# A change to a kernel

A Trainium2 kernel in raw Bass. Each change is traced through the code before it is run; then its result is given, and at the end why.

## The inputs

From the reference program:

~~~python
D_MODEL = 1024
BATCH = 1
SEQ = 512
DEPTH = 2
DEC_BATCH = 1
DEC_SEQ = 64
PAST_LEN = 1024
CHUNK = 64
N_PREV_CHUNKS = 8
N_BAND = N_PREV_CHUNKS + 1
BAND_ROWS = N_PREV_CHUNKS * CHUNK
D_MIX = D_MODEL
HEADS_A = 8
HEAD_DIM_A = 64
WIDTH_A = HEADS_A * HEAD_DIM_A
HEADS_R = 4
HEAD_DIM_R = 128
WIDTH_R = HEADS_R * HEAD_DIM_R
N_PROJ = 3 * WIDTH_A + 4 * WIDTH_R
REL_CLIP = 2 * CHUNK
D_FF = -(-8 * D_MODEL // (3 * 256)) * 256
ROPE_BASE = 10000.0
RMS_EPS = 1e-6
GN_EPS = 1e-5
NEG_INF = -1e30
kernel_name = "hybrid_band_attn_retention_stream_step"
_drawn_inputs = setup_inputs
def setup_inputs(seed: int = 0) -> dict:
    key = jax.random.key(seed)
    ks = jax.random.split(key, 16)
    a_rows = min(BAND_ROWS, PAST_LEN)
    nrm = lambda k, shape, s: jax.random.normal(k, shape, jnp.float32) * s
    return {
        "x_prompt": nrm(ks[0], (BATCH, SEQ, D_MODEL), 1.0),
        "x_sample": nrm(ks[1], (DEC_BATCH, DEC_SEQ, D_MODEL), 1.0),
        "cache_a_k": nrm(ks[2], (DEPTH, DEC_BATCH, a_rows, HEADS_A, HEAD_DIM_A), 1.0),
        "cache_a_v": nrm(ks[3], (DEPTH, DEC_BATCH, a_rows, HEADS_A, HEAD_DIM_A), 1.0),
        "state_ret": nrm(ks[4], (DEPTH, DEC_BATCH, HEADS_R, HEAD_DIM_R, HEAD_DIM_R), 0.5),
        "norm_mix": 1.0 + nrm(ks[5], (DEPTH, D_MODEL), 0.02),
        "w_in": nrm(ks[6], (DEPTH, D_MODEL, N_PROJ), D_MODEL ** -0.5),
        "q_norm": 1.0 + nrm(ks[7], (DEPTH, HEAD_DIM_A), 0.02),
        "k_norm": 1.0 + nrm(ks[8], (DEPTH, HEAD_DIM_A), 0.02),
        "rel_table": nrm(ks[9], (DEPTH, HEADS_A, 2 * REL_CLIP + 1), 0.1),
        "ret_norm": 1.0 + nrm(ks[10], (DEPTH, WIDTH_R), 0.02),
        "w_out": nrm(ks[11], (DEPTH, D_MIX, D_MODEL), D_MIX ** -0.5),
        "norm_ffn": 1.0 + nrm(ks[12], (DEPTH, D_MODEL), 0.02),
        "w_gate": nrm(ks[13], (DEPTH, D_MODEL, D_FF), D_MODEL ** -0.5),
        "w_up": nrm(ks[14], (DEPTH, D_MODEL, D_FF), D_MODEL ** -0.5),
        "w_down": nrm(ks[15], (DEPTH, D_FF, D_MODEL), D_FF ** -0.5),
    }
def setup_inputs(seed=0):
    import zlib
    import numpy as np
    out = dict(_drawn_inputs(seed))
    spreads = {}
    factors = {'q_norm': 8.0,
     'k_norm': 2.693,
     'rel_table': 4.834,
     'ret_norm': 4.476,
     'norm_ffn': 2.759,
     'cache_a_k': 8.0,
     'cache_a_v': 8.0}
    for name, (base, spread) in spreads.items():
        noise = np.random.default_rng([zlib.crc32(name.encode()), seed]).standard_normal(out[name].shape)
        drawn = base * np.exp(spread * noise) if base else spread * noise
        out[name] = __import__('jax').numpy.asarray(drawn.astype(out[name].dtype))
    for name, factor in factors.items():
        out[name] = (out[name] * factor).astype(out[name].dtype)
    return out
~~~

## The kernel

This version passes the check below. Parts that the changes do not touch are left out, as marked.

~~~python
import concourse.bass as bass
from concourse import mybir
from contextlib import ExitStack
F32 = mybir.dt.float32
F32R = mybir.dt.float32r
ALU = mybir.AluOpType
ACT = mybir.ActivationFunctionType
P = 128
DEPTH = 2
D = 1024
KD = D // P
SEQ, DEC = 512, 64
TOK = SEQ + DEC
HALF = TOK // 2
QT = SEQ // P
TT = QT + 1
HA, DA = 8, 64
HR, DR = 4, 128
WA, WR = HA * DA, HR * DR
CHUNK = 64
# ... lines 21 to 28 left out
RING = 2
STRIP = 5 * P
LINE = STRIP + P - 1
GAINS = 2 * KD + 2 + WR // P
EV = RING + KD
RMS_EPS, GN_EPS = 1e-6, 1e-5
MASKED = 1e30
C_ID = 0
# ... lines 37 to 39 left out
C_KDEC = C_QDEC + HR * DEC
# ... lines 41 to 43 left out
C_EPS = C_ONE + 1
# ... lines 45 to 47 left out
def tok(t):
    return slice(t * P, t * P + rows(t))
def rows(t):
    return P if t < QT else DEC
def backwards(ap, n):
    dims = [list(d) for d in ap.ap]
    step, count = dims[-1]
    assert count == n
    dims[-1] = [-step, n]
    return bass.AP(tensor=ap.tensor, offset=ap.offset + step * (n - 1), ap=dims)
def build(nc, x_prompt, x_sample, cache_k, cache_v, state_in, norm_mix, w_in, q_norm, k_norm, rel_table,
# ... lines 59 to 61 left out
    with ctx:
        ROW = TOK * 4
        base = (nc.sbuf_base + 31) // 32 * 32
        A_X = base
        A_MIX = A_X + KD * ROW
# ... lines 67 to 73 stand in the diff
        x = place("x", [P, KD, TOK], F32, A_X)
        mix = place("mix", [P, KD, 2, TOK], F32R, A_MIX)
        qk = place("qk", [P, 2 * WA // P, TOK], F32, A_SH)
# ... lines 77 to 82 stand in the diff
        A_T = A_SH + 24 * ROW
# ... lines 84 to 96 stand in the diff
        gate = qk[:, 4:8, :]
        kd_tok = place("kd_tok", [P, RING, TT, P], F32, A_SH)
        st_tmp = place("st_tmp", [P, 2, DR], F32, A_SH + 5120)
        st_swap = place("st_swap", [P, 2, DR], F32, A_SH + 6144)
        st_out = place("st_out", [P, RING, 2, DR], F32, A_SH + 7168)
        stage = place("stage", [P, TT, D], F32, A_SH)
# ... lines 103 to 106 left out
        w_raw = place("w_raw", [P, RING, FT, P], F32, A_W)
        w_hi = place("w_hi", [P, RING, FT, P], F32R, A_W + RING * UNIT)
        w_lo = place("w_lo", [P, RING, FT, P], F32R, A_W + 2 * RING * UNIT)
        def sb(name, shape, dt=F32):
            return ctx.enter_context(nc.sbuf_tensor(name, shape, dt))
        cst = sb("cst", [P, C_ALL])
# ... lines 113 to 132 stand in the diff
        gni = sb("gni", [P, TT])
        ps = ctx.enter_context(nc.psum_tensor("ps", [P, 8, 512], F32))
        def sem(name):
            return ctx.enter_context(nc.semaphore(name))
        raw_loaded = [sem(f"raw_loaded{s}") for s in range(RING)]
        hi_done, lo_done, w_used, evacuated = sem("hi_done"), sem("lo_done"), sem("w_used"), sem("evacuated")
        ident_in, const_in, gains_in, gains_ps, gains_set, gain_cur = (sem(n) for n in (
# ... lines 140 to 147 left out
        rope_rows = sem("rope_rows")
        qk_sq_hi, qk_sq_lo = sem("qk_sq_hi"), sem("qk_sq_lo")
        qk_stat, qk_root, qk_inv, qk_hi, qk_lo, qk_bcast, qk_normed = (sem(n) for n in (
            "qk_stat", "qk_root", "qk_inv", "qk_hi", "qk_lo", "qk_bcast", "qk_normed"))
        ret_ready, tok_ps, tok_evac, g_silu = (sem(n) for n in ("ret_ready", "tok_ps", "tok_evac", "g_silu"))
        ka_out, va_out = sem("ka_out"), sem("va_out")
        strip_loaded = [sem(f"strip_loaded{s}") for s in range(RING)]
        strip_masked = sem("strip_masked")
# ... lines 156 to 165 stand in the diff
            "kd_ps", "kd_evac", "r_ps", "decayed", "sv_done", "qd_ready"))
        bn_parts, bn_done, gn_root, gn_inv, gn_normed, or_ps, or_done, or_hi, or_lo = (sem(n) for n in (
            "bn_parts", "bn_done", "gn_root", "gn_inv", "gn_normed", "or_ps", "or_done", "or_hi", "or_lo"))
        st_ps, st_sum, st_swapped, st_done = (sem(n) for n in ("st_ps", "st_sum", "st_swapped", "st_done"))
        st_stored = [sem(f"st_stored{s}") for s in range(RING)]
        gate_silu, act_f, act_hi, act_lo = (sem(n) for n in ("gate_silu", "act_f", "act_hi", "act_lo"))
        passed = {e.engine: sem(f"passed_{i}") for i, e in enumerate((nc.gpsimd, nc.scalar, nc.vector, nc.tensor))}
        y_ps, y_out = sem("y_ps"), sem("y_out")
        y_copied = [sem(f"y_copied{i}") for i in range(2)]
        block = ctx.enter_context(nc.Block())
        ident = cst[:, C_ID:C_ID + P]
# ... lines 177 to 179 left out
        def halves(ap):
            return ap.rearrange("p (a b) -> p a b", a=2)
        def head_rows(h):
            return slice(DA * (h % 2), DA * (h % 2) + DA)
        def x_count(l, which):
            return U_LAYER * l + (RING if which == 0 else U_IN + EV)
        def wait_apart(eng, *waits):
            for semaphore, count in waits:
                eng.wait_ge(semaphore, count)
            eng.sem_inc(passed[eng.engine], 1)
# ... lines 190 to 218 stand in the diff
        def _(sp):
            sp.dma_start(cst[:, C_ID:C_ID + P], const[:, C_ID:C_ID + P]).then_inc(ident_in, 16)
            for s in range(2):
                c = slice(D // 2 * s, D // 2 * s + D // 2)
# ... lines 223 to 262 left out
            sp.wait_ge(ka_out, 32 * DEPTH)
            sp.wait_ge(va_out, 32 * DEPTH)
            for s in range(RING):
                sp.wait_ge(st_stored[s], 2 * 16 * HR // RING * DEPTH)
        @block.gpsimd
        def _(pool):
            pool.dma_start(work[0:DEPTH * HA, 2, 0:2 * REL + 1], rel_table.rearrange("l h r -> (l h) r")).then_inc(rel_in, 16)
            pool.wait_ge(line_made, 1)
# ... lines 271 to 288 stand in the diff
                    if p:
                        wait_apart(pool, (kct_ps, HA // 2 * l + p))
# ... lines 291 to 324 stand in the diff
                    wait_apart(pool, (st_done, HR * l + h + 1))
                    for i, dst in enumerate((ns_prompt, ns_sample)):
                        pool.dma_start(dst[l, 0, h], st_out[:, h % RING, i, :]).then_inc(st_stored[h % RING], 16)
        @block.scalar
        def _(eng):
# ... lines 330 to 363 left out
            with eng.Fori(0, DEPTH) as l:
# ... lines 365 to 377 left out
                for n in range(8):
# ... lines 379 to 382 left out
                    nc.scalar.activation(sq_hi[:, n, :], qk[:, n, :], ACT.Square).then_inc(qk_sq_hi, 1)
# ... lines 384 to 387 left out
                nc.scalar.activation(qk_root_col[:, 0:SEQ], ps[0:16, 6, :], ACT.Sqrt, scale=1.0 / DA,
                                     bias=cst[0:16, C_EPS:C_EPS + 1])
                nc.scalar.activation(qk_root_col[:, SEQ:TOK], ps[0:16, 7, 0:DEC], ACT.Sqrt, scale=1.0 / DA,
# ... lines 391 to 397 stand in the diff
                    if i % 2 == 0:
                        unit_hi(FIRST_HALF + i // 2 + 1)
# ... lines 400 to 405 stand in the diff
                    tok_copy(l, 1, vr, t)
                def cache_keys(p):
# ... lines 408 to 452 stand in the diff
                    nc.scalar.activation(mix[:, p, 0, :], q_rev[:, p, :], ACT.Copy).then_inc(ot_hi, 1)
                def ret_keys(h):
# ... lines 455 to 457 left out
                    for t in range(TT):
                        bank, c = (0, P * t) if t < QT else (1, 0)
                        last = nc.scalar.activation(kd_tok[0:rows(t), h % 2, t, :], ps[0:rows(t), bank, c:c + P], ACT.Copy,
                                                    scale=cst[0:rows(t), C_KDEC + HR * t + h:C_KDEC + HR * t + h + 1])
# ... lines 462 to 543 left out
        def _(dve):
# ... lines 545 to 596 left out
            with dve.Fori(0, DEPTH) as l:
# ... lines 598 to 610 left out
                for n in range(2):
# ... lines 612 to 618 stand in the diff
                last.then_inc(rope_rows, 1)
# ... lines 620 to 638 left out
                def half_unit(i):
                    n, half = FIRST_HALF + i // 2, i % 2
                    c = slice(HALF * half, HALF * half + HALF)
                    bank = ps[:, half_bank(i), 0:HALF]
                    if half == 0:
                        dve.wait_ge(half_ps, UNITS_H * l + n - FIRST_HALF + 1)
                    else:
                        projected(U_LAYER * l + n)
                    out = evacuated if half else half_out
                    if n < FIRST_HALF + 8:
                        if i >= 2:
                            dve.wait_ge(ret_ready, 16 * l + i - 1)
                        dst, H = qk_ret[:, n - FIRST_HALF, c], P // 2
                        nc.vector.tensor_tensor(dst, bank, rcos[:, c], ALU.mult)
                        nc.vector.tensor_tensor(vt[0:H, 0, c], bank[H:P, :], rsin[H:P, c], ALU.mult)
                        nc.vector.tensor_tensor(vt[H:P, 0, c], bank[0:H, :], rsin[0:H, c], ALU.mult).then_inc(out, 1)
                        dve.wait_ge(*(out, U_LAYER * l + n + EV + 1) if half else (out, UNITS_H * l + n - FIRST_HALF + 1))
                        nc.vector.tensor_tensor(dst, dst, vt[:, 0, c], ALU.add).then_inc(ret_ready, 1)
                    else:
                        j = n - FIRST_HALF - 8
                        if i == 16 + half:
                            dve.wait_ge(ret_ready, 16 * l + 16)
                        dst = vt[:, j, c] if j < 4 else gate[:, j - 4, c]
                        nc.vector.tensor_tensor(dst, bank, row_f[:, c], ALU.mult).then_inc(out, 1)
                    if half == 0:
                        unit_lo(n + 1)
                def qk_normalise(i):
# ... lines 666 to 669 left out
                    if j < 4:
# ... lines 671 to 673 left out
                        dst = backwards(q_rev[:, j, SEQ:TOK], DEC)
                    else:
                        nc.vector.scalar_tensor_tensor(src[0], src[0], g, ps[:, b, :], ALU.mult, ALU.mult)
                        dst = src[1]
                    nc.vector.scalar_tensor_tensor(dst, src[1], g, ps[:, b + 1, 0:DEC], ALU.mult, ALU.mult).then_inc(qk_normed, 1)
                dve.wait_ge(rope_rows, l + 1)
                for i in range(PRE):
                    if i == 0:
                        dve.wait_ge(tok_ps, 3 * TT * l + TT)
                    half_unit(i)
# ... lines 684 to 738 stand in the diff
                    c = SEQ - w if t < QT else SEQ - P
# ... lines 740 to 785 left out
                def states(h):
                    H = P // 2
# ... lines 788 to 898 left out
        def _(pe):
# ... lines 900 to 907 left out
            def unit(n, slot, nk, src, ready=None, bank=None, midway=None):
# ... lines 909 to 912 left out
                for k in range(nk):
# ... lines 914 to 916 left out
                        midway()
# ... lines 918 to 924 stand in the diff
                                            start=True, stop=True)
                last.then_inc(rms_stat, 1)
            def rms_spread(l, which):
                pe.wait_ge(rms_inv, 2 * l + which + 1)
                for t in range(TT):
                    r = rows(t)
                    dst = ps[:, 7, tok(t)] if t < QT else ps[:, 6, P:P + DEC]
# ... lines 932 to 962 left out
            with pe.Fori(0, DEPTH) as l:
# ... lines 964 to 989 left out
                def half_unit(i):
                    n, half = FIRST_HALF + i // 2, i % 2
                    if half == 0:
                        pe.wait_ge(lo_done, U_LAYER * l + n + RING + 1)
                    if i < 2:
                        pe.wait_ge(evacuated, U_LAYER * l + n - 2 + EV + 1)
                    elif half == 0:
                        pe.wait_ge(half_out, UNITS_H * l + n - FIRST_HALF)
                    else:
                        pe.wait_ge(evacuated, U_LAYER * l + n - 1 + EV + 1)
                    for k in range(KD):
                        for j, (w, part) in enumerate(PASSES):
                            last = nc.tensor.matmul(ps[:, half_bank(i), 0:HALF], w[:, n % 2, k, :],
                                                    mix[:, k, part, HALF * half:HALF * half + HALF],
                                                    start=k == 0 and j == 0, stop=k == KD - 1 and j == 2)
                    last.then_inc(w_used if half else half_ps, 1)
# ... lines 1006 to 1015 left out
                for i in range(PRE):
# ... lines 1017 to 1021 left out
                    elif i <= 4:
                        if i == 1:
                            pe.wait_ge(qk_lo, l + 1)
                            pe.wait_ge(tok_evac, 3 * TT * l + TT)
                        spread_roots(2 * i - 2)
                        spread_roots(2 * i - 1)
# ... lines 1028 to 1135 stand in the diff
                    if h:
                        pe.wait_ge(st_sum, HR * l + h)
                    for t in range(TT):
                        dst = ps[:, 0, tok(t)] if t < QT else ps[0:DEC, 1, 0:P]
                        last = nc.tensor.transpose(dst, qk_ret[:, 4 + h, tok(t)], ident)
# ... lines 1141 to 1184 left out
                def ret_out(h):
                    pe.wait_ge(gn_normed, HR * l + h + 1)
                    pe.wait_ge(st_sum, HR * l + h + 1)
                    for t in range(TT):
                        r = rows(t)
                        dst = ps[:, 0, tok(t)] if t < QT else ps[:, 1, 0:DEC]
                        last = nc.tensor.transpose(dst, o_tok[0:r, h % 2, t, :], ident[0:r, 0:r])
                    last.then_inc(or_ps, 1)
                pe.wait_ge(ret_ready, 16 * l + 16)
# ... lines 1194 to 1200 stand in the diff
                        half_unit(FIRST_R + AT_R.index(k))
# ... lines 1202 to 1205 left out
                    if k == 2:
                        pe.wait_ge(tok_evac, 3 * TT * l + 3 * TT)
# ... lines 1208 to 1283 left out
    scale = DR ** -0.5
# ... lines 1285 to 1304 left out
    return c.astype(np.float32), np.repeat(np.eye(16, dtype=np.float32), DA, axis=1), decay.astype(np.float32)
# ... lines 1306 to 1311 left out
    const, spread, decay = tables()
# ... lines 1313 to 1318 left out
    lines = nc.dram_tensor("bias_lines", (DEPTH * HA, 6 * P), F32, kind="Internal").ap()
# ... lines 1320 to 1322 left out
~~~

## The check

Each version is built for the chip and then run in the instruction-level simulator with its race detector on. The run must end, and the outputs must be finite and agree with the reference within bounds. A version can fail by a data race, a semaphore race, a deadlock, NaN or inf, wrong values, a read of memory that it has not written, or a refusal by the build. The simulator fills memory that was never written with NaN and refuses most reads of bytes that still belong to an earlier tile.

## Change 1, to the kernel above

~~~diff
--- before.py
+++ after.py
@@ -67,7 +67,8 @@
         A_SH = A_MIX + 2 * KD * ROW
         A_W = A_SH + 2 * KD * ROW + 2 * FT * ROW
         UNIT = FT * P * 4
-        A_MISC = A_W + 3 * RING * UNIT
+        A_ATT = A_W + 3 * RING * UNIT
+        A_MISC = A_ATT + 2 * RING * 2 * SEQ * 4
         def place(name, shape, dt, at):
             return nc.alloc_sbuf_tensor_at(name, shape, dt, offset=at)
         nc.alloc_sbuf_tensor("arena", [P, (A_MISC - base) // 4], F32)
@@ -77,6 +78,7 @@
         kc_tok = place("kc_tok", [P, QT, P], F32, A_SH)
         kc_t = place("kc_t", [P, SEQ], F32, A_SH + SEQ * 4)
         vc_tok = place("vc_tok", [P, RING, QT, P], F32, A_SH + 2 * SEQ * 4)
+        qbd = place("qbd", [P, RING, P], F32, A_SH + 2 * SEQ * 4 + RING * QT * P * 4)
         q_rev = place("q_rev", [P, WA // P, TOK], F32, A_SH + 8 * ROW)
         vt = place("vt", [P, 4, TOK], F32, A_SH + 12 * ROW)
         qk_ret = place("qk_ret", [P, 8, TOK], F32, A_SH + 16 * ROW)
@@ -84,13 +86,14 @@
         va = place("va", [P, TT, WA], F32, A_T)
         vr = place("vr", [P, TT, WR], F32, A_T + TT * WA * 4)
         qk_part = place("qk_part", [16, 2, TOK], F32R, A_T + TT * WA * 4)
+        spread = place("spread", [16, KD * P], F32, A_T)
         spread_r = place("spread_r", [16, KD * P], F32R, A_T + TT * WA * 4 + 2 * TOK * 4)
         sel_r = place("sel_r", [P, KD * 16], F32R, A_T + TT * WA * 4 + (2 * TOK + KD * P) * 4)
         assert 2 * TOK + KD * P + KD * 16 <= TT * WR
         sq_hi = place("sq_hi", [P, KD, TOK], F32R, A_SH + 8 * ROW)
         sq_lo = place("sq_lo", [P, KD, TOK], F32R, A_SH + 16 * ROW)
         A_S2 = A_T + 2 * TT * WA * 4
-        strip = place("strip", [P, RING, STRIP], F32, A_S2)
+        strip_even = place("strip_even", [P, 2, STRIP], F32, A_S2)
         dmask = place("dmask", [P, RING, SEQ], F32, A_S2 + RING * STRIP * 4)
         s_in = place("s_in", [P, HR, DR], F32, A_S2 + RING * STRIP * 4 + RING * SEQ * 4)
         assert A_S2 + RING * STRIP * 4 + RING * SEQ * 4 + HR * DR * 4 <= A_W
@@ -113,20 +116,23 @@
         row_f = sb("row_f", [P, TOK])
         rcos = sb("rcos", [P, TOK])
         rsin = sb("rsin", [P, TOK])
-        work = sb("work", [P, 3, TOK])
-        pt = sb("pt", [P, RING, SEQ])
-        o_tok = sb("o_tok", [P, RING, TT, P])
+        sc = place("sc", [P, RING, 2, SEQ], F32, A_ATT)
+        pt = place("pt", [P, RING, 2, SEQ], F32, A_ATT + RING * 2 * SEQ * 4)
+        work = place("work", [P, 3, TOK], F32, A_ATT)
+        o_tok = place("o_tok", [P, RING, TT, P], F32, A_ATT + RING * 2 * SEQ * 4)
+        sc_dec = sc.rearrange("p r a b -> p r (a b)")
+        strip_odd = sb("strip_odd", [P, 2, STRIP])
+        strips = (strip_even, strip_odd)
         qd = sb("qd", [P, RING, DEC])
-        spread = sb("spread", [16, KD * P])
         qk_root_col, qk_col = work[0:16, 1, :], work[0:16, 2, :]
-        gain_rows = pt[0:DEPTH * GAINS, 0, 0:P]
+        gain_rows = pt[0:DEPTH * GAINS, 0, 0, 0:P]
         gains = sb("gains", [P, DEPTH + 1, GAINS])
         gain = sb("gain", [P, GAINS])
         root = sb("root", [P, TT])
         inv = sb("inv", [P, TT])
-        least = sb("least", [P, 4])
-        sums = sb("sums", [P, RING, TT])
-        rsum = sb("rsum", [P, RING, TT])
+        least = sb("least", [P, RING, 2])
+        sums = sb("sums", [P, RING, 2])
+        rsum = sb("rsum", [P, RING, 2])
         bn = sb("bn", [P, TT, 6])
         mv = sb("mv", [P, TT, 2])
         gnr = sb("gnr", [P, TT])
@@ -156,10 +162,10 @@
         kc_loaded = sem("kc_loaded")
         vc_loaded = [sem(f"vc_loaded{s}") for s in range(RING)]
         kct_ps, kct_evac = sem("kct_ps"), sem("kct_evac")
-        s_ps, biased, exped, pt_ps, pt_dve, pt_act, pv_done = (sem(n) for n in (
-            "s_ps", "biased", "exped", "pt_ps", "pt_dve", "pt_act", "pv_done"))
-        sums_inv, o_normed, ot_ps, ot_out, ot_hi, ot_lo = (sem(n) for n in (
-            "sums_inv", "o_normed", "ot_ps", "ot_out", "ot_hi", "ot_lo"))
+        s_ps, biased, exped, sums_inv, p_scaled, pt_ps, pt_out, pv_done = (sem(n) for n in (
+            "s_ps", "biased", "exped", "sums_inv", "p_scaled", "pt_ps", "pt_out", "pv_done"))
+        qbd_zero, qbd_ready, spread_in_sb, spread_set = sem("qbd_zero"), sem("qbd_ready"), sem("spread_in_sb"), sem("spread_set")
+        ot_out, ot_hi, ot_lo = sem("ot_out"), sem("ot_hi"), sem("ot_lo")
         dmask_loaded = [sem(f"dmask_loaded{s}") for s in range(RING)]
         state_loaded = sem("state_loaded")
         kd_ps, kd_evac, r_ps, decayed, sv_done, qd_ready = (sem(n) for n in (
@@ -190,29 +196,21 @@
         FIRST_OUT = U_IN
         FIRST_FFN = U_IN + U_OUT
         DOWN = 2 * FT
-        ITEMS_A = [(h, t) for h in range(HA) for t in range(TT)]
+        PAIRS = HA // 2
+        ITEMS_A = [(p, t) for p in range(PAIRS) for t in range(TT)]
         ITEMS_R = [(h, t) for h in range(HR) for t in range(TT)]
         NA, NR = len(ITEMS_A), len(ITEMS_R)
-        STEPS_A = NA + 4
+        STEPS_A = NA + 2
         FIRST_HALF = 3 * WA // P
         UNITS_H = U_IN - FIRST_HALF
         PRE = 6
-        AT_A = [2] + [k for k in range(1, NA + 1) if k % TT in (0, TT - 1)] + [NA + 2]
+        AT_A = [k for k in range(STEPS_A) if k % TT != QT - 1]
         AT_R = [k for k in range(1, NR + 1) if k % TT in (0, TT - 1)]
         FIRST_R = PRE + len(AT_A)
         assert FIRST_R + len(AT_R) == 2 * UNITS_H and FIRST_R == 2 * (UNITS_H - HR)
         NORM_ORDER = [j + 4 * i for j in range(4) for i in range(2)]
         def tok_bank(group, t):
             return 4 + t % (4 if group < 2 else 3)
-        def by_act(k):
-            return ITEMS_A[k][1] >= QT - 1
-        def pt_out(l, k):
-            n = sum(by_act(j) == by_act(k) for j in range(k + 1))
-            total = sum(by_act(j) == by_act(k) for j in range(NA))
-            return (pt_act if by_act(k) else pt_dve, total * l + n)
-        def head_before(k):
-            h, i = divmod(k - 3, TT)
-            return h - 1 if i == 0 and 1 <= h <= HA else None
         def half_bank(i):
             return i % 2 if i < FIRST_R else 6 + i % 2
         @block.sync
@@ -271,18 +269,18 @@
             pool.dma_start(lines[:, 0:LINE], work[0:DEPTH * HA].rearrange("p a b -> p (a b)")[:, 0:LINE]).then_inc(line_out, 16)
             pool.wait_ge(raw_loaded[0], 16)
             pool.dma_start(cst[:, P:C_ALL], const[:, P:C_ALL]).then_inc(const_in, 16)
-            pool.dma_start(spread[:], spread_in).then_inc(const_in, 16)
             pool.wait_ge(line_out, 16)
             with pool.Fori(0, DEPTH) as l:
-                def load_strip(h):
-                    if h >= RING:
-                        wait_apart(pool, (biased, NA * l + TT * (h - RING + 1)))
-                    window = lines[bass.ds(l * HA + h, 1), 0:STRIP]
-                    src = bass.AP(tensor=window.tensor, offset=window.offset, ap=[[1, P], [1, STRIP]])
-                    pool.dma_start(strip[:, h % RING, :], src).then_inc(strip_loaded[h % RING], 16)
-                def mask_strip(h):
-                    wait_apart(pool, (strip_loaded[h % RING], 16 * (HA // RING) * l + 16 * (h // RING + 1)))
-                    nc.gpsimd.memset(strip[CHUNK:P, h % RING, STRIP - CHUNK:STRIP], MASKED).then_inc(strip_masked, 1)
+                def load_strips(p):
+                    if p >= RING:
+                        wait_apart(pool, (biased, NA * l + TT * (p - RING + 1)))
+                    for hh in range(2):
+                        window = lines[bass.ds(l * HA + 2 * p + hh, 1), 0:STRIP]
+                        src = bass.AP(tensor=window.tensor, offset=window.offset, ap=[[1, P], [1, STRIP]])
+                        pool.dma_start(strips[p % 2][:, hh, :], src).then_inc(strip_loaded[p % 2], 16)
+                def mask_strips(p):
+                    wait_apart(pool, (strip_loaded[p % 2], 32 * (PAIRS // RING) * l + 32 * (p // RING + 1)))
+                    nc.gpsimd.memset(strips[p % 2][CHUNK:P, :, STRIP - CHUNK:STRIP], MASKED).then_inc(strip_masked, 1)
                 def cache_of(src, p):
                     return src[l, 0, :, 2 * p:2 * p + 2, :].rearrange("(t p) h d -> p t (h d)", p=P)
                 def load_cached_keys(p):
@@ -291,34 +289,36 @@
                     pool.dma_start(kc_tok[:], cache_of(cache_k, p)).then_inc(kc_loaded, 16)
                 def load_cached_values(p):
                     if p >= RING:
-                        wait_apart(pool, (pv_done, NA * l + 2 * TT * (p - RING + 1)))
+                        wait_apart(pool, (pv_done, NA * l + TT * (p - RING + 1)))
                     pool.dma_start(vc_tok[:, p % RING, :, :], cache_of(cache_v, p)).then_inc(vc_loaded[p % RING], 16)
                 def load_mask(h):
                     if h >= RING:
                         wait_apart(pool, (decayed, NR * l + TT * (h - RING + 1)))
                     pool.dma_start(dmask[:, h % RING, :], decay[h]).then_inc(dmask_loaded[h % RING], 16)
                 wait_apart(pool, (w_used, U_LAYER * l + RING + 1))
+                pool.dma_start(spread[:], spread_in).then_inc(spread_in_sb, 16)
+                for p in range(RING):
+                    load_strips(p)
                 for h in range(RING):
-                    load_strip(h)
                     load_mask(h)
                 pool.dma_start(s_in[:], state_in[l, 0].rearrange("h d e -> d h e")).then_inc(state_loaded, 16)
-                for h in range(RING):
-                    mask_strip(h)
+                for p in range(RING):
+                    mask_strips(p)
                 wait_apart(pool, (qk_normed, 8 * l + 8))
                 load_cached_keys(0)
                 for p in range(RING):
                     load_cached_values(p)
+                nc.gpsimd.memset(qbd[0:DA, :, DA:P], 0.0)
+                nc.gpsimd.memset(qbd[DA:P, :, 0:DA], 0.0).then_inc(qbd_zero, 1)
                 wait_apart(pool, (tok_evac, 3 * TT * l + 2 * TT))
                 pool.dma_start(nk_prompt[l, 0].rearrange("(t p) h d -> p t (h d)", p=P), vr[:, 0:QT, :]).then_inc(ka_out, 16)
                 pool.dma_start(nk_sample[l, 0].rearrange("p h d -> p (h d)"), vr[0:DEC, QT, :]).then_inc(ka_out, 16)
                 load_cached_keys(1)
-                for h in range(RING, HA):
-                    load_strip(h)
-                    mask_strip(h)
-                    p = h // 2 + 1
-                    if h % 2 and p < HA // 2:
-                        load_cached_keys(p)
-                        load_cached_values(p)
+                for p in range(RING, PAIRS):
+                    load_strips(p)
+                    mask_strips(p)
+                    load_cached_values(p)
+                    load_cached_keys(p)
                 for h in range(HR):
                     if h + RING < HR:
                         load_mask(h + RING)
@@ -391,7 +391,8 @@
                                      bias=cst[0:16, C_EPS:C_EPS + 1]).then_inc(qk_root, 1)
                 unit_hi(11)
                 unit_hi(12)
-                nc.scalar.activation(spread_r[:], spread[:], ACT.Copy)
+                eng.wait_ge(spread_in_sb, 16 * l + 16)
+                nc.scalar.activation(spread_r[:], spread[:], ACT.Copy).then_inc(spread_set, 1)
                 eng.wait_ge(qk_inv, l + 1)
                 nc.scalar.activation(qk_part[:, 0, :], qk_col, ACT.Copy).then_inc(qk_hi, 1)
                 def half_unit(i):
@@ -400,6 +401,7 @@
                 for i in range(PRE):
                     half_unit(i)
                     if i == 0:
+                        eng.wait_ge(spread_set, l + 1)
                         for t in range(TT):
                             tok_copy(l, 0, va, t)
                 for t in range(TT):
@@ -408,45 +410,51 @@
                     eng.wait_ge(kct_ps, HA // 2 * l + p + 1)
                     nc.scalar.activation(kc_t[:], ps[:, 6, :], ACT.Copy).then_inc(kct_evac, 1)
                 def attn_out(p):
-                    eng.wait_ge(ot_ps, HA // 2 * l + p + 1)
+                    eng.wait_ge(pv_done, NA * l + TT * (p + 1))
                     nc.scalar.activation(q_rev[:, p, 0:SEQ].rearrange("p (t q) -> p t q", t=QT),
-                                         backwards(ps[:, 7, :].rearrange("p (t q) -> p t q", t=QT), P), ACT.Copy)
-                    nc.scalar.activation(q_rev[:, p, SEQ:TOK], backwards(ps[:, 2, 0:DEC], DEC), ACT.Copy).then_inc(ot_out, 1)
+                                         backwards(ps[:, 6, :].rearrange("p (t q) -> p t q", t=QT), P), ACT.Copy)
+                    nc.scalar.activation(q_rev[:, p, SEQ:TOK], backwards(ps[:, 1, HALF:HALF + DEC], DEC), ACT.Copy).then_inc(ot_out, 1)
                 def probs_out(k):
-                    h, t = ITEMS_A[k]
+                    p, t = ITEMS_A[k]
                     eng.wait_ge(pt_ps, NA * l + k + 1)
-                    eng.wait_ge(pv_done, NA * l + k - 1)
+                    if k >= 2:
+                        eng.wait_ge(pv_done, NA * l + k - 1)
                     if t < QT:
-                        nc.scalar.activation(pt[:, k % 2, :], ps[:, 4 + k % 2, :], ACT.Copy).then_inc(pt_act, 1)
+                        w = P * (t + 1)
+                        nc.scalar.activation(pt[:, k % 2, :, 0:w], ps[:, 4:6, 0:w], ACT.Copy).then_inc(pt_out, 1)
                     else:
-                        c = QT * DEC
-                        nc.scalar.activation(pt[:, k % 2, 0:c], ps[:, 4 + k % 2, 0:c], ACT.Copy)
-                        nc.scalar.activation(pt[0:DEC, k % 2, c:c + DEC], ps[0:DEC, 4 + k % 2, c:c + DEC],
-                                             ACT.Copy).then_inc(pt_act, 1)
+                        nc.scalar.activation(pt[:, k % 2, 0, :], ps[:, 4, :], ACT.Copy)
+                        nc.scalar.activation(pt[0:DEC, k % 2, 1, 0:P], ps[0:DEC, 5, 0:P], ACT.Copy).then_inc(pt_out, 1)
                 def exponentials(k):
-                    h, t = ITEMS_A[k]
-                    r, w = rows(t), P * (t + 1) if t < QT else TOK
-                    if k >= 2 * TT:
-                        eng.wait_ge(sums_inv, HA * l + h - 1)
+                    p, t = ITEMS_A[k]
                     eng.wait_ge(biased, NA * l + k + 1)
-                    nc.scalar.activation(work[0:r, k % 3, 0:w], work[0:r, k % 3, 0:w], ACT.Exp, scale=-1.0,
-                                         bias=least[0:r, k % 4:k % 4 + 1],
-                                         accum_out=sums[0:r, h % 2, t:t + 1]).then_inc(exped, 1)
+                    if k >= 2:
+                        eng.wait_ge(sums_inv, NA * l + k - 1)
+                    if t < QT:
+                        for hh in range(2):
+                            e = sc[:, k % 2, hh, 0:P * (t + 1)]
+                            last = nc.scalar.activation(e, e, ACT.Exp, scale=-1.0, bias=least[:, k % 2, hh:hh + 1],
+                                                        accum_out=sums[:, k % 2, hh:hh + 1])
+                    else:
+                        e = sc_dec[:, k % 2, 0:TOK]
+                        last = nc.scalar.activation(e, e, ACT.Exp, scale=-1.0, bias=least[:, k % 2, 0:1],
+                                                    accum_out=sums[:, k % 2, 0:1])
+                    last.then_inc(exped, 1)
                 for k in range(STEPS_A):
-                    if k < NA and head_before(k - 1) in range(1, HA, 2):
-                        attn_out(head_before(k - 1) // 2)
-                    if k % (2 * TT) == 1 and k < NA:
-                        cache_keys(k // (2 * TT))
-                    if 0 <= k - 2 < NA and by_act(k - 2):
-                        probs_out(k - 2)
+                    if k >= TT + 2 and (k - 2) % TT == 0:
+                        attn_out((k - 2) // TT - 1)
                     if k < NA:
                         exponentials(k)
+                    if k % TT == 2 and k < NA:
+                        cache_keys(k // TT)
+                    if 1 <= k <= NA:
+                        probs_out(k - 1)
                     if k in AT_A:
                         half_unit(PRE + AT_A.index(k))
+                attn_out(PAIRS - 1)
                 eng.wait_ge(ka_out, 32 * l + 32)
                 for t in range(3):
                     tok_copy(l, 2, vr, t)
-                attn_out(HA // 2 - 1)
                 def attn_hi(p):
                     eng.wait_ge(w_used, U_LAYER * l + U_IN + RING)
                     eng.wait_ge(ot_out, HA // 2 * l + p + 1)
@@ -612,7 +620,7 @@
                     scaled(U_LAYER * l + n, n % 2, qk[:, n, :])
                 projected(U_LAYER * l + 2)
                 nc.vector.tensor_tensor(halves(qk[:, 2, :]), ps[:, 4:6, 0:HALF], halves(row_f[:]), ALU.mult).then_inc(evacuated, 1)
-                dve.wait_ge(const_in, 32)
+                dve.wait_ge(const_in, 16)
                 for dst, table in ((rcos, cos), (rsin, sin)):
                     nc.vector.tensor_tensor(dst[:, 0:SEQ], row_f[:, 0:SEQ], table, ALU.mult)
                     last = nc.vector.tensor_tensor(dst[:, SEQ:TOK], row_f[:, SEQ:TOK], table[:, 0:DEC], ALU.mult)
@@ -684,55 +692,58 @@
                     if 1 <= i <= 4:
                         qk_normalise(2 * i - 2)
                         qk_normalise(2 * i - 1)
+                def decode_queries(p):
+                    if p == 0:
+                        dve.wait_ge(qbd_zero, l + 1)
+                        dve.wait_ge(qk_normed, 8 * l + 8)
+                    if p >= RING:
+                        dve.wait_ge(s_ps, NA * l + TT * (p - RING + 1))
+                    nc.vector.tensor_copy(qbd[0:DA, p % 2, 0:DA], q_rev[0:DA, p, SEQ:TOK])
+                    nc.vector.tensor_copy(qbd[DA:P, p % 2, DA:P], q_rev[DA:P, p, SEQ:TOK]).then_inc(qbd_ready, 1)
                 def add_bias(k):
-                    h, t = ITEMS_A[k]
-                    r, w = rows(t), P * (t + 1) if t < QT else TOK
+                    p, t = ITEMS_A[k]
                     waits = [(s_ps, NA * l + k + 1)]
                     if t == 0:
-                        waits.append((strip_masked, HA * l + h + 1))
-                    if k >= 3:
-                        waits.append((pt_ps, NA * l + k - 2))
+                        waits.append((strip_masked, PAIRS * l + p + 1))
+                    if k >= 2:
+                        waits.append((pt_ps, NA * l + k - 1))
                     wait_apart(dve, *waits)
-                    if t < QT:
-                        src, bias = ps[:, 2 + t % 2, 0:w], strip[:, h % RING, STRIP - w:STRIP]
-                        dst = work[:, k % 3, 0:w]
-                    else:
-                        src, bias = ps[0:r, 2:4, 0:HALF], halves(strip[P - DEC:P, h % RING, 0:TOK])
-                        dst = halves(work[0:r, k % 3, :])
-                    nc.vector.tensor_tensor_reduce(out=dst, in0=src, in1=bias, scale=1.0, scalar=3e38, op0=ALU.add,
-                                                   op1=ALU.min, accum_out=least[0:r, k % 4:k % 4 + 1]).then_inc(biased, 1)
-                def probs_out(k):
-                    h, t = ITEMS_A[k]
-                    dve.wait_ge(pt_ps, NA * l + k + 1)
-                    if k >= 2:
-                        dve.wait_ge(pv_done, NA * l + k - 1)
-                    nc.vector.tensor_copy(pt[:, k % 2, 0:P * (t + 1)], ps[:, 4 + k % 2, 0:P * (t + 1)]).then_inc(pt_dve, 1)
-                def head_normalise(h):
-                    dve.wait_ge(exped, NA * l + TT * (h + 1))
-                    nc.vector.reciprocal(rsum[:, h % 2, 0:QT], sums[:, h % 2, 0:QT])
-                    nc.vector.reciprocal(rsum[0:DEC, h % 2, QT:TT], sums[0:DEC, h % 2, QT:TT]).then_inc(sums_inv, 1)
-                    dve.wait_ge(sums_inv, HA * l + h + 1)
-                    dve.wait_ge(pv_done, NA * l + TT * (h + 1))
-                    p, c = h // 2, DA * (h % 2)
-                    if p >= RING:
-                        dve.wait_ge(ot_ps, HA // 2 * l + p - 1)
-                    nc.vector.tensor_tensor(o_tok[:, p % 2, 0:QT, c:c + DA],
-                                            ps[:, 6 + h % 2, 0:QT * DA].rearrange("p (t d) -> p t d", t=QT),
-                                            rsum[:, h % 2, 0:QT].unsqueeze(2).to_broadcast([P, QT, DA]), ALU.mult)
-                    nc.vector.tensor_scalar(o_tok[0:DEC, p % 2, QT, c:c + DA], ps[0:DEC, 6 + h % 2, QT * DA:TT * DA],
-                                            rsum[0:DEC, h % 2, QT:TT], None, ALU.mult).then_inc(o_normed, 1)
+                    strip = strips[p % 2]
+                    for hh in range(2):
+                        if t < QT:
+                            r, w = slice(0, P), P * (t + 1)
+                            src, bias, dst = ps[:, 2 + hh, 0:w], strip[:, hh, STRIP - w:STRIP], sc[:, k % 2, hh, 0:w]
+                            c = hh
+                        else:
+                            r = head_rows(hh)
+                            src, bias = ps[r, 2:4, 0:HALF], halves(strip[P - DEC:P, hh, 0:TOK])
+                            dst = halves(sc_dec[r, k % 2, 0:TOK])
+                            c = 0
+                        last = nc.vector.tensor_tensor_reduce(out=dst, in0=src, in1=bias, scale=1.0, scalar=3e38, op0=ALU.add,
+                                                              op1=ALU.min, accum_out=least[r, k % 2, c:c + 1])
+                    last.then_inc(biased, 1)
+                def scale_probs(k):
+                    p, t = ITEMS_A[k]
+                    n = 2 if t < QT else 1
+                    dve.wait_ge(exped, NA * l + k + 1)
+                    nc.vector.reciprocal(rsum[:, k % 2, 0:n], sums[:, k % 2, 0:n]).then_inc(sums_inv, 1)
+                    dve.wait_ge(sums_inv, NA * l + k + 1)
+                    for hh in range(n):
+                        e = sc[:, k % 2, hh, 0:P * (t + 1)] if t < QT else sc_dec[:, k % 2, 0:TOK]
+                        last = nc.vector.tensor_scalar(e, e, rsum[:, k % 2, hh:hh + 1], None, ALU.mult)
+                    last.then_inc(p_scaled, 1)
                 def attn_lo(p):
                     dve.wait_ge(ot_hi, HA // 2 * l + p + 1)
                     nc.vector.tensor_tensor(mix[:, p, 1, :], q_rev[:, p, :], mix[:, p, 0, :].bitcast(F32), ALU.subtract).then_inc(ot_lo, 1)
-                for k in range(STEPS_A):
-                    if head_before(k) is not None:
-                        head_normalise(head_before(k))
+                for k in range(STEPS_A + 1):
                     if k < NA:
                         add_bias(k)
-                    if 0 <= k - 2 < NA and not by_act(k - 2):
-                        probs_out(k - 2)
-                    if k in AT_A:
-                        half_unit(PRE + AT_A.index(k))
+                    if k - 1 in AT_A:
+                        half_unit(PRE + AT_A.index(k - 1))
+                    if k % TT == 1 and k < NA:
+                        decode_queries(k // TT)
+                    if k < NA:
+                        scale_probs(k)
                 def mask_scores(k):
                     h, t = ITEMS_R[k]
                     r, w = rows(t), P * (t + 1) if t < QT else DEC
@@ -918,7 +929,7 @@
                     last = passes(bank, slot, k, nk, src)
                 last.then_inc(w_used, 1)
             def rms_sums(l, which, sq):
-                pe.wait_ge(const_in, 32)
+                pe.wait_ge(const_in, 16)
                 pe.wait_ge(sq_sum, (KD - 1) * (2 * l + which + 1))
                 for t in range(TT):
                     last = nc.tensor.matmul(ps[0:rows(t), 6, t:t + 1], sq[:, 0, tok(t)], cst[:, C_ONE:C_ONE + 1],
@@ -1028,108 +1039,86 @@
                 pe.wait_ge(qk_normed, 8 * l + 8)
                 to_tokens(l, 1, qk[:, 4:8, :])
                 def cache_keys(p):
-                    pe.wait_ge(kc_loaded, 16 * (HA // 2) * l + 16 * (p + 1))
+                    pe.wait_ge(kc_loaded, 16 * PAIRS * l + 16 * (p + 1))
                     if p:
-                        pe.wait_ge(s_ps, NA * l + 2 * TT * p)
-                        pe.wait_ge(o_normed, HA * l + 2 * p - 1)
-                    else:
-                        pe.wait_ge(tok_evac, 3 * TT * l + 2 * TT)
+                        pe.wait_ge(s_ps, NA * l + TT * p)
+                        pe.wait_ge(kct_evac, PAIRS * l + p)
                     for t in range(QT):
-                        last = nc.tensor.transpose(ps[:, 6, P * t:P * t + P], kc_tok[:, t, :], ident)
+                        last = nc.tensor.transpose(ps[:, 7, P * t:P * t + P], kc_tok[:, t, :], ident)
                     last.then_inc(kct_ps, 1)
                 def scores(k):
-                    h, t = ITEMS_A[k]
-                    hr = head_rows(h)
-                    q, keys = q_rev[hr, h // 2, tok(t)], qk[hr, 4 + h // 2, :]
-                    waits = []
-                    if t in (0, QT) and k:
-                        waits.append((biased, NA * l + k))
-                    elif k >= 2:
-                        waits.append((biased, NA * l + k - 1))
-                    if t == QT and h % 2 == 0:
-                        waits.append((kct_evac, HA // 2 * l + h // 2 + 1))
-                        if h:
-                            waits.append((ot_out, HA // 2 * l + h // 2))
+                    p, t = ITEMS_A[k]
+                    keys = qk[:, 4 + p, :]
+                    waits = [(biased, NA * l + k)] if k else []
                     if t < QT:
                         for semaphore, count in waits:
                             pe.wait_ge(semaphore, count)
-                        nc.tensor.matmul(ps[:, 2 + t % 2, 0:P * (t + 1)], q, keys[:, 0:P * (t + 1)],
-                                         start=True, stop=True).then_inc(s_ps, 1)
+                        for hh in range(2):
+                            hr = head_rows(hh)
+                            last = nc.tensor.matmul(ps[:, 2 + hh, 0:P * (t + 1)], q_rev[hr, p, tok(t)], keys[hr, 0:P * (t + 1)],
+                                                    start=True, stop=True)
                     else:
+                        waits.append((kct_evac, PAIRS * l + p + 1))
+                        waits.append((qbd_ready, PAIRS * l + p + 1))
                         wait_apart(pe, *waits)
-                        cached = kc_t[hr, :]
-                        nc.tensor.matmul(ps[0:DEC, 2, 0:HALF], q, cached[:, 0:HALF], start=True, stop=True)
-                        nc.tensor.matmul(ps[0:DEC, 3, 0:SEQ - HALF], q, cached[:, HALF:SEQ], start=True, stop=True)
-                        nc.tensor.matmul(ps[0:DEC, 3, SEQ - HALF:HALF], q, keys[:, SEQ:TOK],
-                                         start=True, stop=True).then_inc(s_ps, 1)
+                        q = qbd[:, p % 2, :]
+                        nc.tensor.matmul(ps[:, 2, 0:HALF], q, kc_t[:, 0:HALF], start=True, stop=True)
+                        nc.tensor.matmul(ps[:, 3, 0:SEQ - HALF], q, kc_t[:, HALF:SEQ], start=True, stop=True)
+                        last = nc.tensor.matmul(ps[:, 3, SEQ - HALF:HALF], q, keys[:, SEQ:TOK], start=True, stop=True)
+                    last.then_inc(s_ps, 1)
                 def probs(k):
-                    h, t = ITEMS_A[k]
-                    waits = [(exped, NA * l + k + 1)]
-                    if k >= 2:
-                        waits.append(pt_out(l, k - 2))
+                    p, t = ITEMS_A[k]
+                    waits = [(p_scaled, NA * l + k + 1)]
+                    if k:
+                        waits.append((pt_out, NA * l + k))
                     wait_apart(pe, *waits)
-                    b, src = 4 + k % 2, work[:, k % 3, :]
+                    if t < QT:
+                        for hh in range(2):
+                            for s in range(t + 1):
+                                last = nc.tensor.transpose(ps[:, 4 + hh, P * s:P * s + P], sc[:, k % 2, hh, P * s:P * s + P], ident)
+                    else:
+                        for s in range(QT):
+                            nc.tensor.transpose(ps[:, 4, P * s:P * s + P], sc_dec[:, k % 2, P * s:P * s + P], ident)
+                        last = nc.tensor.transpose(ps[0:DEC, 5, 0:P], sc_dec[:, k % 2, SEQ:TOK], ident)
+                    last.then_inc(pt_ps, 1)
+                def values(k):
+                    p, t = ITEMS_A[k]
+                    waits = [(pt_out, NA * l + k + 1)]
+                    if t == 0 and p:
+                        waits.append((ot_out, PAIRS * l + p))
+                    if t == QT:
+                        waits.append((vc_loaded[p % RING], 16 * (PAIRS // RING) * l + 16 * (p // RING + 1)))
+                    wait_apart(pe, *waits)
                     if t < QT:
                         for s in range(t + 1):
-                            last = nc.tensor.transpose(ps[:, b, P * s:P * s + P], src[:, P * s:P * s + P], ident)
+                            for hh in range(2):
+                                last = nc.tensor.matmul(ps[head_rows(hh), 6, tok(t)], va[:, s, DA * (2 * p + hh):DA * (2 * p + hh) + DA],
+                                                        pt[:, k % 2, hh, P * s:P * s + P], start=s == 0, stop=s == t)
                     else:
-                        idr = ident[0:DEC, 0:DEC]
                         for s in range(QT):
-                            nc.tensor.transpose(ps[:, b, DEC * s:DEC * s + DEC], src[0:DEC, P * s:P * s + P], idr)
-                        last = nc.tensor.transpose(ps[0:DEC, b, QT * DEC:TT * DEC], src[0:DEC, SEQ:TOK], idr)
-                    last.then_inc(pt_ps, 1)
-                def values(k):
-                    h, t = ITEMS_A[k]
-                    b, c, src = 6 + h % 2, DA * h, pt[:, k % 2, :]
-                    pe.wait_ge(*pt_out(l, k))
-                    if t == 0 and h >= 2:
-                        pe.wait_ge(o_normed, HA * l + h - 1)
-                    if t == 0 and h % 2 == 0:
-                        pe.wait_ge(kct_evac, HA // 2 * l + h // 2 + 1)
-                    if t == 0 and h % 2 and h > 1:
-                        pe.wait_ge(ot_out, HA // 2 * l + h // 2)
-                    if t < QT:
-                        for s in range(t + 1):
-                            last = nc.tensor.matmul(ps[:, b, DA * t:DA * t + DA], src[:, P * s:P * s + P], va[:, s, c:c + DA],
-                                                    start=s == 0, stop=s == t)
-                    else:
-                        p = h // 2
-                        pe.wait_ge(vc_loaded[p % RING], 16 * (HA // 2 // RING) * l + 16 * (p // RING + 1))
-                        vc = vc_tok[:, p % RING, :, :]
-                        out = ps[0:DEC, b, QT * DA:TT * DA]
-                        for s in range(QT):
-                            nc.tensor.matmul(out, src[:, DEC * s:DEC * s + DEC], vc[:, s, DA * (h % 2):DA * (h % 2) + DA],
-                                             start=s == 0, stop=False)
-                        last = nc.tensor.matmul(out, src[0:DEC, QT * DEC:TT * DEC], va[0:DEC, QT, c:c + DA],
-                                                start=False, stop=True)
+                            for hh in range(2):
+                                nc.tensor.matmul(ps[head_rows(hh), 1, HALF:HALF + DEC], vc_tok[:, p % RING, s, DA * hh:DA * hh + DA],
+                                                 pt[:, k % 2, 0, P * s + DA * hh:P * s + DA * hh + DA], start=s == 0, stop=False)
+                        for hh in range(2):
+                            last = nc.tensor.matmul(ps[head_rows(hh), 1, HALF:HALF + DEC], va[0:DEC, QT, DA * (2 * p + hh):DA * (2 * p + hh) + DA],
+                                                    pt[0:DEC, k % 2, 1, DA * hh:DA * hh + DA], start=False, stop=True)
                     last.then_inc(pv_done, 1)
-                def pair_out(p):
-                    pe.wait_ge(o_normed, HA * l + 2 * p + 2)
-                    pe.wait_ge(biased, NA * l + min(2 * TT * (p + 1) + QT - 1, NA))
-                    for t in range(TT):
-                        r = rows(t)
-                        dst = ps[:, 7, tok(t)] if t < QT else ps[:, 2, 0:DEC]
-                        last = nc.tensor.transpose(dst, o_tok[0:r, p % 2, t, :], ident[0:r, 0:r])
-                    last.then_inc(ot_ps, 1)
                 pe.wait_ge(evacuated, U_LAYER * l + FIRST_HALF + EV)
+                pe.wait_ge(tok_evac, 3 * TT * l + 2 * TT)
                 for k in range(STEPS_A):
+                    if k < NA:
+                        scores(k)
                     if k in AT_A:
                         half_unit(PRE + AT_A.index(k))
-                    if k < NA:
-                        scores(k)
-                    if k % (2 * TT) == 1 and k < NA:
-                        cache_keys(k // (2 * TT))
-                    if 0 <= k - 2 < NA:
-                        probs(k - 2)
-                    if 0 <= k - 3 < NA:
-                        values(k - 3)
-                    if k < NA and head_before(k) in range(1, HA, 2):
-                        pair_out(head_before(k) // 2)
+                    if k % TT == 2 and k < NA:
+                        cache_keys(k // TT)
+                    if 1 <= k <= NA:
+                        probs(k - 1)
+                    if k >= 2:
+                        values(k - 2)
                 pe.wait_ge(evacuated, U_LAYER * l + U_IN - HR + EV)
-                pe.wait_ge(*pt_out(l, NA - 1))
-                pe.wait_ge(o_normed, HA * l + HA - 1)
+                pe.wait_ge(ot_out, PAIRS * l + PAIRS)
                 to_tokens(l, 2, vt, range(3))
-                pair_out(HA // 2 - 1)
                 def ret_keys(h):
                     if h >= 2:
                         pe.wait_ge(or_done, HR * l + h - 1)
@@ -1194,7 +1183,6 @@
                 pe.wait_ge(state_loaded, 16 * l + 16)
                 ret_keys(0)
                 to_tokens(l, 2, vt, range(3, TT))
-                pe.wait_ge(ot_out, HA // 2 * l + HA // 2)
                 for k in range(NR + 2):
                     h, i = k // TT, k % TT
                     if k in AT_R:
~~~

### Trace

1. The diff in order.
 - Arena: A_ATT holds `sc`, `pt`, with `work` over `sc` and `o_tok` over `pt`. `qbd` lies after `vc_tok`; `spread` moves over `va`; strips become `strip_even` and `strip_odd`; `least`, `sums`, `rsum` are per item.
 - Semaphores: `p_scaled`, `pt_out`, `qbd_zero`, `qbd_ready`, `spread_in_sb`, `spread_set` arrive; `pt_dve`, `pt_act`, `o_normed`, `ot_ps` go.
 - Items are (pair, t), NA = 20, STEPS_A = 22, new AT_A.
 - gpsimd: strips per pair, `spread` load, `qbd` memsets, new load order.
 - scalar: `spread_in_sb` wait, `attn_out` from banks 6 and 1, all `probs_out`, pairwise exponentials.
 - vector: `const_in` 16, `decode_queries`, `add_bias`, `scale_probs`.
 - tensor: `cache_keys` into bank 7, pair scores in banks 2 and 3, probs in 4 and 5, values in 6 and 1; `pair_out` is removed.

2. Space. `work`, `pt`, `o_tok` and `spread` as separate tensors took 6912+4096+5120+4096 = 20224 bytes. Now A_ATT takes 16384 and `strip_odd` 5120, 21504 in all. Growth is about 1.3 KB. `C_ALL` and `FT` are in omitted lines, so the total cannot be formed and a refusal stays possible but unshown.

3. Overlays in A_SH. `vc_tok` ends at 8192 and `qbd` takes 1024 bytes to 9216, exactly the end of `qk[:, 0:4]`, since 4·2304 = 9216. Could queries still be live there? The memsets follow `wait_apart(pool, (qk_normed, 8 * l + 8))`, which closes that. `st_out` (7168 to 9216) is written in retention, after the PE's attention work.

4. `spread` over `va`, 4096 bytes on 16 partitions. The load follows `w_used` U_LAYER·l+3, the gate the strips use. Its reader waits `spread_in_sb` 16l+16, and `tok_copy(l, 0, va, t)` waits `spread_set`. The count 16 for `const_in` matches its one remaining DMA; any wait in omitted lines cannot be judged.

5. Schedule counts. AT_A is 0..21 without 3, 8, 13, 18: 18 entries, FIRST_R = 24. AT_R has 8, total 32 = 2·16, so the assert holds. DVE takes `half_unit` for k-1 up to step 22, which covers entry 21.

6. Strips. Two DMAs of 16 per pair, two pairs per slot and layer: the wait is 64l + 32(p//2+1). For p = 0 it is 32; for p = 3, 64 in layer 0. All increments to that point are needed, so no partial count meets it. Reload at p = 2 waits `biased` 5, and p = 3 waits 10. `strip_masked` rises once per pair, matching `PAIRS * l + p + 1`.

7. Ring of `sc`. `add_bias(2)` writes slot 0 after `pt_ps` ≥ 1, so after `probs(0)` transposed it. At k = 19 it waits 18, `probs(17)`. `exponentials(k)` waits `biased` k+1 and, for `sums`, `sums_inv` k-1. `scale_probs` waits `exped`, then its own `sums_inv` before using `rsum`. The Trainium skill, VectorE perf modes page, says the DRAIN after each DVE op does not make a same-engine scalar read safe; the `sums_inv` wait supplies the semaphore. Ordered.

8. Decode scores. `qbd` is block diagonal, 128 × 128, so rows 0:64 of banks 2 and 3 get head 0 and rows 64:128 head 1. Widths are 288, 224 and 64. `decode_queries(0)` waits `qbd_zero`; pair 2 waits `s_ps` 5. The PE waits `qbd_ready` p+1 and `kct_evac` p+1. The second operand of `add_bias` is SBUF and the first PSUM, so the two-SBUF-input quadrant rule is not touched. Legal.

9. Cached keys, the relocated bank. The PE now writes
 `last = nc.tensor.transpose(ps[:, 7, P * t:P * t + P], kc_tok[:, t, :], ident)`.
 Who evacuates bank 7? The scalar `cache_keys` is an unchanged context line:
 `nc.scalar.activation(kc_t[:], ps[:, 6, :], ACT.Copy).then_inc(kct_evac, 1)`.
 It reads bank 6. No printed line of attention copies bank 7 into `kc_t`. For p = 0, `kc_t` receives whatever bank 6 holds, so the decode scores of every pair use wrong keys.

10. Is the bank 6 read even ordered? Step k = 2 on PE: `scores(2)`, `half_unit`, `cache_keys(0)` (`kct_ps` = 1), `probs(1)`, `values(0)`. The last writes `ps[head_rows(hh), 6, tok(t)]`, bank 6 columns 0:128. Its waits for t = 0, p = 0 are only `(pt_out, NA * l + 1)`. That increment comes from scalar `probs_out(0)` at step 1. The scalar copy of bank 6 stands later in scalar program order, at step 2 after `exponentials(2)`. `probs(1)` waits `p_scaled` 2 and `pt_out` 1, which need only `exponentials(1)` and `probs_out(0)`, from scalar step 1. The first wait on `kct_evac` is in `scores(4)`, two steps later. So nothing orders the ACT read of bank 6 against the PE write of bank 6: both start after `kct_ps` = 1 may be reached, with no edge either way.

11. The middle case, p = 1, k = 7. ACT reads bank 6 after `attn_out(0)`. PE's `values(5)` waits `ot_out` 1, given by `attn_out(0)`, which precedes the ACT copy in the same step. Again unordered. The last case, k = 17, has `values(15)` waiting on `ot_out` 3 and the same gap. Every pair and both layers carry it. The Trainium skill, PSUM page, says TensorE writing and ScalarE reading one bank and quadrant at once is a collision.

12. Bank 1, shared by `half_unit` (columns 0:288) and decode output (288:352). At k = 6, AT_A.index(6) = 5, so i = 11 and bank 1. PE then issues `values(4)` into bank 1 columns 288:352, while DVE evacuates unit 11 only at its step 7. Does anything separate them? `values(4)` waits `pt_out` 5 and `vc_loaded`, nothing of `evacuated`. Bytes are disjoint, but the bank and quadrants are the same, so a bank conflict is possible there as well. The bits are safe: each group in `values` is issued without a break, and the two heads sit in different quadrants.

13. Deadlock check. `cache_keys(2)` at k = 12 needs its load, which needs `pv_done` 5 (`values(4)`, k = 6) and `kct_ps` 2 (k = 7). Pair 3 needs `biased` 10 before `add_bias(15)`, and `pv_done` 10 (k = 11) before its cached values and keys are loaded. `kct_evac` is still incremented by the wrong-bank copy, so nothing hangs.

14. Weighing. The `kc_t` copy from bank 6 races with `values(0)` on every schedule, at step 2 of the first layer, long before the outputs can be compared. The wrong keys would give wrong decode values, but later. The bank 1 overlap is a weaker case of the same class. Space is a residual unknown. The forecast is that the race detector reports unordered accesses to PSUM bank 6.

Verdict before the run: it fails with a data race (chance of passing: 3 in 100).

### Result

The version failed with a data race.

~~~text
PsumBankConflict: PSUM bank conflict (core 0): Activation READ(ps) and the earlier PE WRITE(ps) both use PSUM bank 6, partitions 0-31, and nothing orders them: the earlier instruction is PE instruction #964 and engine Activation is only synchronized with PE instructions through #959.
Prior Instruction I-4207 :  PE Matmult out=[dt.float32@ps_set+3072:[[4096, 64], [1, 128]]] in=[dt.float32@pt_82_set:[[2048, 128], [1, 128]], dt.float32@va_59_set:[[2560, 128], [1, 64]]] start_tensor_calc=True stop_tensor_calc=True tile_size=(128, 64) tile_position=(0, 0) 
Current Instruction I-817 : ACT Activation wait:S[kct_ps]>=R[Activation_tmp_814] out=[dt.float32@kc_t_53_set:[[512, 128], [1, 512]]] in=[dt.float32@ps_set+3072:[[4096, 128], [1, 512]], 0, 1, 0] func=ActivationFunctionType.Copy  update:S[kct_evac]++1
~~~

## Trying a fix

Steps 9 and 10 found it: I-817, the bank 6 read behind `kct_ps`, meets I-4207, a `values` write of bank 6, ordered only through #959 against #964. The repair reads bank 7. Step 12's bank 1 sharing likewise lacks an edge for `half_unit(23)` against `values(19)`.

~~~diff
--- before.py
+++ after.py
@@ -409,5 +409,5 @@
                 def cache_keys(p):
                     eng.wait_ge(kct_ps, HA // 2 * l + p + 1)
-                    nc.scalar.activation(kc_t[:], ps[:, 6, :], ACT.Copy).then_inc(kct_evac, 1)
+                    nc.scalar.activation(kc_t[:], ps[:, 7, :], ACT.Copy).then_inc(kct_evac, 1)
                 def attn_out(p):
                     eng.wait_ge(pv_done, NA * l + TT * (p + 1))
@@ -739,4 +739,6 @@
                     if k < NA:
                         add_bias(k)
+                    if k > TT and k % TT == 2:
+                        dve.wait_ge(ot_out, PAIRS * l + (k - 2) // TT)
                     if k - 1 in AT_A:
                         half_unit(PRE + AT_A.index(k - 1))
~~~

Bank 7 is now filled and read under `kct_ps` and `kct_evac`. At vector steps 7, 12, 17 and 22 `ot_out` counts 1 to 4 put the bank 1 read behind `values` and `attn_out`; earlier `add_bias` waits ordered only the first three against the PE. `attn_out` needs no later vector work, so no cycle appears. Left-out retention lines that use `pt` or `work` remain the main risk. Chance of passing: 77 in 100.

The patched version passed the check.

The run confirms that the patched version is race-free and agrees with the reference under the check; it was not run on a chip. The bank 7 read cures the reported fault. The two edits were not tested apart, and no run showed the bank 1 fault that the `ot_out` wait targets, so the need for that wait rests on the code. In each layer it makes four half-unit evacuations wait for `attn_out`. The pairwise design stays.

## Why change 1 failed

The deciding rule, in the message and the Trainium skill's PSUM page, is that two engines may not touch one bank and quadrant unordered. In the passing kernel the copy matched PE transposes into bank 6, and `values` for t = 0 of an even head waited for `kct_evac`. A chip would compute wrong decode scores: the two accesses may collide, and in any order the copy takes the wrong keys (not run).

The trace in hindsight. Steps 9 and 10 decided it, and both hold. Step 12 is false in its example: the DVE evacuates half unit 11 only after `add_bias(7)` has waited for `s_ps` 8, which comes from `scores(7)`, and the PE issues that after `values(4)`.

A bank 1 fault is still real in the failing version, between other accesses. `attn_out(0)` on ACT and the DVE's evacuation of half unit 11 both read bank 1 with no order between them, and the PSUM page counts reads against reads. For the last pair, `values(19)` writes bank 1 while the DVE may be reading half unit 23 there, as no `add_bias` stands between. No message shows either. In the patched version the `ot_out` waits order both.

Step 2's space doubt is settled, as the failing version built. Step 4's doubt about omitted `const_in` waits is settled as far as the check goes: the patched version leaves those waits alone and passed.

To carry over. When a change moves a PSUM result to another bank, find the reader on the other engine even if its line is outside the diff. Then check, for the old bank and the new one, which wait orders any two engines' accesses to one quadrant, reads included.
